# A change to a kernel

A Trainium2 kernel in raw Bass. Each change is traced through the code before it is run; then its result is given, and at the end why.

## The inputs

From the reference program:

~~~python
D_MODEL = 2048
BATCH = 1
SEQ = 512
DEPTH = 1
D_INNER = D_MODEL
GLA_WIDTH = D_INNER // 2
GLA_HEADS = 4
GLA_HEAD_V = GLA_WIDTH // GLA_HEADS
GLA_HEAD_K = GLA_HEAD_V // 2
GLA_KEY_WIDTH = GLA_HEADS * GLA_HEAD_K
GLA_LOWRANK = 16
GLA_TAU = 16.0
HGRN_WIDTH = D_INNER - GLA_WIDTH
HGRN_EXPAND = 128
HGRN_HEADS = HGRN_WIDTH // HGRN_EXPAND
HGRN_HEAD_V = HGRN_WIDTH // HGRN_HEADS
CHUNK = 64
EPS = 1e-6
SPLIT_SIZES = (GLA_KEY_WIDTH, GLA_KEY_WIDTH, GLA_WIDTH, GLA_WIDTH, GLA_LOWRANK,
               HGRN_WIDTH, HGRN_WIDTH, HGRN_WIDTH, HGRN_WIDTH)
D_PROJ = sum(SPLIT_SIZES)
kernel_name = "hymba_gla_hgrn2_parallel_layer"
_drawn_inputs = setup_inputs
def setup_inputs(seed: int = 0) -> dict:
    key = jax.random.key(seed)
    ks = jax.random.split(key, 12)
    f32 = jnp.float32
    x = jax.random.normal(ks[0], (BATCH, SEQ, D_MODEL), f32)
    norm_w = 1.0 + 0.02 * jax.random.normal(ks[1], (DEPTH, D_MODEL), f32)
    w_in = jax.random.normal(ks[2], (DEPTH, D_MODEL, D_PROJ), f32) * D_MODEL ** -0.5
    gla_w_up = jax.random.normal(ks[3], (DEPTH, GLA_LOWRANK, GLA_KEY_WIDTH), f32) * GLA_LOWRANK ** -0.5
    gla_b_up = 0.1 * jax.random.normal(ks[4], (DEPTH, GLA_KEY_WIDTH), f32)
    gla_norm_w = 1.0 + 0.02 * jax.random.normal(ks[5], (DEPTH, GLA_WIDTH), f32)
    hgrn_lb_logits = 0.5 * jax.random.normal(ks[6], (DEPTH + 1, HGRN_WIDTH), f32)
    hgrn_norm_w = 1.0 + 0.02 * jax.random.normal(ks[7], (DEPTH, HGRN_WIDTH), f32)
    w_out = jax.random.normal(ks[8], (DEPTH, D_INNER, D_MODEL), f32) * D_INNER ** -0.5
    final_norm_w = 1.0 + 0.02 * jax.random.normal(ks[9], (D_MODEL,), f32)
    return {"x": x, "norm_w": norm_w, "w_in": w_in, "gla_w_up": gla_w_up,
            "gla_b_up": gla_b_up, "gla_norm_w": gla_norm_w,
            "hgrn_lb_logits": hgrn_lb_logits, "hgrn_norm_w": hgrn_norm_w,
            "w_out": w_out, "final_norm_w": final_norm_w}
def setup_inputs(seed=0):
    import zlib
    import numpy as np
    out = dict(_drawn_inputs(seed))
    spreads = {}
    factors = {'gla_b_up': 3.589, 'gla_norm_w': 7.445, 'hgrn_norm_w': 7.912, 'final_norm_w': 2.786}
    for name, (base, spread) in spreads.items():
        noise = np.random.default_rng([zlib.crc32(name.encode()), seed]).standard_normal(out[name].shape)
        drawn = base * np.exp(spread * noise) if base else spread * noise
        out[name] = __import__('jax').numpy.asarray(drawn.astype(out[name].dtype))
    for name, factor in factors.items():
        out[name] = (out[name] * factor).astype(out[name].dtype)
    return out
~~~

## The kernel

This version passes the check below. Parts that the changes do not touch are left out, as marked.

~~~python
from contextlib import ExitStack
import concourse.bass as bass
from concourse import mybir
ALU = mybir.AluOpType
ACT = mybir.ActivationFunctionType
F32 = mybir.dt.float32
F32R = mybir.dt.float32r
U8 = mybir.dt.uint8
P = 128
T = 512
D = 2048
NT = T // P
KT = D // P
GLA_H, HG_H = 4, 8
LOWRANK = 16
TAU = 16.0
EPS = 1e-6
SCALE = float(P) ** -0.5
GW = 512
PK = 2
NP = KT // PK
RAW, SPL = 2, 4
LEAD = 3
C_GQ, C_GK, C_GV, C_GG = 0, 512, 1024, 2048
C_LR = 3072
# ... lines 26 to 35 stand in the diff
NL, PACKED = 5, 4
NEAR = 4
# ... lines 38 to 40 left out
NB, BW = 4, P // 4
# ... lines 42 to 45 left out
LN_SHIFT = 2
# ... lines 47 to 54 left out
HT = T // 2
# ... lines 56 to 58 left out
PRODUCTS = [("Z", "A11"), ("W", "A12"), ("X", "A11"), ("Y", "S1"), ("X", "S2"), ("W", "A22"), ("Y", "S4"), ("X", "S3"),
# ... lines 60 to 66 left out
WEIGHTS = [(1, "B11"), (0, "B21"), (0, "B11"), (0, "X1"), (0, "X2"), (0, "X4"), (0, "B22"), (0, "X3"),
# ... lines 68 to 72 left out
NPROD = len(PRODUCTS)
QP = 4
# ... lines 75 to 80 left out
    def __init__(self, eng, sem, i=0, per=0):
        self.eng, self.sem, self.i, self.per, self.n = eng, sem, i, per, 0
# ... lines 83 to 87 left out
def hymba_kernel(nc, x, norm_w, w_in, gla_w_up, gla_b_up, gla_norm_w, lb_logits, hgrn_norm_w, w_out,
                 final_norm_w, out):
    with ExitStack() as ctx:
        place = {}
# ... lines 92 to 96 left out
        def sem(name):
            return ctx.enter_context(nc.semaphore(name))
        h_hi = sb("h_hi", [P, KT, T], F32R)
        h_lo = sb("h_lo", [P, KT, T], F32R)
        raw = sb("raw", [P, RAW, PK, GW])
        w_hi = sb("w_hi", [P, SPL, PK, GW], F32R)
        w_lo = sb("w_lo", [P, SPL, PK, GW], F32R)
        feat = sb("feat", [P, 24, T])
        val = sb("val", [P, NT, 1024])
# ... lines 106 to 127 left out
        ident = sb("ident", [P, P])
# ... lines 129 to 133 left out
        cst = sb("cst", [P, 4])
        rsum = sb("rsum", [P, NT])
        rs = sb("rs", [P, 4 * NT])
# ... lines 137 to 150 left out
        vst_h = [nc.alloc_sbuf_tensor_at(f"vst_h{i}", [P, NT, P], F32, offset=place["val"] + i * T * 4)
                 for i in range(2)]
        sq_first = nc.alloc_sbuf_tensor_at("sq_first", [P, T], F32, offset=place["val"] + 2 * T * 4)
        kl.append(nc.alloc_sbuf_tensor_at("kl2", [P, T], F32, offset=place["val"] + 3 * T * 4))
        main = [ps(f"main{c}") for c in range(4)]
        sc = [ps("sc0"), ps("sc1")]
        po = ps("po")
# ... lines 158 to 165 stand in the diff
        junk = feat[:, 20:24, :].rearrange("p a n -> p (a n)")
        lr_raw = bcum[:, 0:KT * LOWRANK].rearrange("p (k r) -> p k r", k=KT)
        wup = ex[1]
        lr3 = sq_lo
# ... lines 170 to 177 left out
        def d_operand(name, n):
            ks, ts = slice(n * PK, (n + 1) * PK), slice(0, HT)
# ... lines 180 to 202 left out
        def stationary(name, k, a):
            ts, late = slice(a * P, (a + 1) * P), slice(HT + a * P, HT + (a + 1) * P)
            if name in ("S1", "S2", "S4"):
                j = ("S1", "S2", "S4").index(name)
                return s_hi[:, j, k, ts], s_lo[:, j, k, ts]
# ... lines 208 to 214 stand in the diff
        up_in = sem("up_in")
        raw_in = [sem(f"raw_in{s}") for s in range(RAW)]
        x2_in = [sem(f"x2_in{t}") for t in range(NT)]
        chain_in = [sem(f"chain_in{q}") for q in range(QP)]
# ... lines 219 to 230 left out
        cst_ok, ones_ok, onesr_ok = sem("cst_ok"), sem("ones_ok"), sem("onesr_ok")
        a_step, v_step, p_step = sem("a_step"), sem("v_step"), sem("p_step")
        lb_arg, z_ok, k_ok, y_fn, ysum, yrt = (sem(n) for n in ("lb_arg", "z_ok", "k_ok", "y_fn", "ysum", "yrt"))
        mid_ok, ln_ok, s_step, norm_ok = sem("mid_ok"), sem("ln_ok"), sem("s_step"), sem("norm_ok")
# ... lines 235 to 241 stand in the diff
        lrw_hi, lrw_ok, lr_ps, lr_ok = sem("lrw_hi"), sem("lrw_ok"), sem("lr_ps"), sem("lr_ok")
        lr_hi = sem("lr_hi")
        z_ps, z_abs = sem("z_ps"), sem("z_abs")
        hi_ok, lo_ok, piece_done = sem("hi_ok"), sem("lo_ok"), sem("piece_done")
        full = sem("full")
        free = [sem(f"free{c}") for c in range(4)]
# ... lines 248 to 254 stand in the diff
        lvl_ok, sc_ps, sc_ok = sem("lvl_ok"), sem("sc_ps"), sem("sc_ok")
# ... lines 256 to 294 left out
        def _(sp):
            def group(src, col, G, pieces=range(NP)):
                for p in pieces:
# ... lines 298 to 300 left out
                    if not (isinstance(n, int) and n < 2 * RAW):
                        early = RAW if isinstance(n, int) and n < 3 * RAW else 0
                        sp.wait_ge(lo_ok, n - last - early + 1)
                    rows = src[p * PK * P:(p + 1) * PK * P, bass.ds(col, GW)]
                    if isinstance(n, int) and RAW <= n < 2 * RAW:
                        sp.dma_start(first_raw[:, s, :, :], rows.rearrange("(k p) n -> p k n", p=P)).then_inc(
# ... lines 307 to 325 stand in the diff
            group(w_in, C_GK, G_A + 1)
            for d in range(ND):
                idx, q = d // QP, d % QP
                name = D_PRODUCTS[idx][2]
                if idx == 0:
                    sp.wait_ge(lo_ok, D_N + d - RAW + 1)
                    sp.dma_start(raw[:, q % RAW, :, :], weight_piece(2, name, q)).then_inc(raw_in[q % RAW], 16)
# ... lines 333 to 379 left out
        def _(pool):
            n = [0]
            def step(ins):
                n[0] += 1
                ins.then_inc(p_step, 1)
                pool.wait_ge(p_step, n[0])
# ... lines 386 to 417 left out
            pool.sem_inc(consts, 1)
            paced = [1]
# ... lines 420 to 431 stand in the diff
                    pool.wait_ge(w_copied[pair * len(XS) + j], 16 * QP)
                    if source in XS:
                        pool.wait_ge(w_added[pair * len(XS) + XS.index(source)], 16 * QP)
                    for q in range(QP):
                        pace()
                        pool.dma_start(w_sum[pair, j, q], weight_piece(pair, source, q), accum_op=ALU.add,
                                       max_dma_last_dim=4 * PK * GW).then_inc(
                            w_added[pair * len(XS) + j], 16)
        @block.tensor
        def _(pe):
            def products(p, c, tokens_stationary):
# ... lines 443 to 470 left out
                def f():
                    pe.wait_ge(kd_ok, at["H"] + 1)
                    for c in range(3):
                        mm = pe.transpose(st[:, c * P:(c + 1) * P], kd[:, c * P:(c + 1) * P], ident[:, :])
                    mm.then_inc(kT_ps, 1)
                return f
            def head_tasks(at):
# ... lines 478 to 539 left out
                if "T" in at:
                    todo.setdefault(at["T"], []).append(transposes_of(at))
                for l in range(NL):
                    todo.setdefault(at["L"][l], []).append(level(l))
                for xx in range(nx):
                    todo.setdefault(at["U"][xx], []).append(update(xx))
# ... lines 546 to 581 stand in the diff
                mm.then_inc(lr_ps, 1)
            def parameters():
                pe.wait_ge(par_in, 64)
                pe.transpose(po[:, 0:R_END], prow[0:R_END, 0:P], ident[0:R_END, 0:R_END]).then_inc(par_ps, 1)
            def decay_inputs():
                pe.wait_ge(lr_ok, 1)
# ... lines 588 to 615 stand in the diff
                hi, lo = d_operand(name, q)
                for kk in range(PK):
                    for a in range(2):
                        ts = slice(a * P, (a + 1) * P)
                        for j, (left, right) in enumerate(((hi[:, kk, ts], w_hi[:, q, kk, :]),
                                                           (hi[:, kk, ts], w_lo[:, q, kk, :]),
                                                           (lo[:, kk, ts], w_hi[:, q, kk, :]))):
                            mm = pe.matmul(d_banks[bank][a][:, :], left, right,
# ... lines 624 to 653 left out
            def hg_pair(m, more=True):
                todo = {}
                for u in range(2):
# ... lines 657 to 660 left out
                    todo = both(todo, head_tasks(hg_at(m, u) | dict(L=[z + 4, z + 4, z + 4, y + 9, y + 9], U=[z + 4],
                                                                    O=[y + 11], M=y + 14)))
# ... lines 663 to 702 left out
        def _(act):
            step = Steps(act, a_step)
            def split(G, p):
# ... lines 706 to 709 left out
                first = isinstance(G, int) and RAW <= G * NP + q < 2 * RAW
                if first:
                    act.wait_ge(first_in[q % RAW], 16)
                elif isinstance(G, int) and G * NP + q < RAW:
                    act.wait_ge(raw_in[q % RAW], 16)
                else:
# ... lines 716 to 723 stand in the diff
                        split(G, p)
                    for f in tasks.get(p, ()):
                        f()
                for c in range(4):
                    wait_bank(act, G, c)
                    take(c)
                for f in tasks.get("end", ()):
                    f()
            def head(at, q_tile):
# ... lines 733 to 742 left out
                def values():
                    for xx in range(nx):
                        to = vst[xx] if nx == 2 else vst_h[slot]
                        act.dma_start(to[:, :, :], vd[bass.ds(at["R"] + xx, 1), :, :, :].rearrange(
                            "o p c n -> p (o c) n")).then_inc(values_in(at)[xx if nx == 2 else slot], 16)
# ... lines 748 to 753 left out
                    def f():
                        e(N_ARG[l], ex[EXL[l]][:, :], ex[EXL[l]][:, :])
# ... lines 756 to 788 left out
                def rstd():
                    act.wait_ge(ms_ps, H + 1)
                    act.activation(po[:, :], po[:, :], ACT.Ln, bias=cst[:, 0:1],
                                   scale=2.0 ** -LN_SHIFT / (P * nx)).then_inc(ln_ok, 1)
                    act.wait_ge(ln_ok, H + 1)
                    act.activation(po[:, :], po[:, :], ACT.Exp, bias=cst[:, 1:2], scale=-0.5).then_inc(rstd_ok, 1)
                return dict(decay=decay, early=early, values=values, level=level, quads=quads, keys=keys, far=far, take=take, rstd=rstd)
# ... lines 796 to 844 stand in the diff
            def bounds():
                act.wait_ge(lb_arg, 1)
                step(act.activation(lbt[:, :], lbt[:, :], ACT.Exp))
# ... lines 848 to 857 stand in the diff
                for h, bank in enumerate(side):
# ... lines 859 to 866 left out
            def store(tile, scale=1.0, func=ACT.Copy):
                def f(c):
                    act.activation(feat[:, tile(c), :], main[c][:, :], func, scale=scale).then_inc(free[c], 1)
                return f
            def values_out(half, c):
                def f():
                    act.wait_ge(free[c], G_V + half + 1)
                    act.dma_start(vd[4 * half:4 * half + 4, :, c, :].rearrange("x p n -> p x n"),
# ... lines 875 to 883 stand in the diff
                        act.wait_ge(v_out, 128)
                    act.wait_ge(d_summed, d_sum(name) + n + 1)
# ... lines 886 to 894 stand in the diff
                    for a in range(2):
                        act.dma_start(vd[8 + 4 * half:12 + 4 * half, :, tile + a, :].rearrange("x p n -> p x n"),
                                      feat[:, slot + a, :].rearrange("p (x n) -> p x n", x=4)).then_inc(hi_out, 16)
                return f
            def copies(pieces, slot, bank):
                def f():
                    act.wait_ge(piece_done, D_N + pieces)
                    for a in range(2):
                        mm = act.activation(feat[:, slot + a, :], d_banks[bank][a][:, :], ACT.Copy)
                    mm.then_inc(d_copied, 1)
# ... lines 905 to 975 left out
                def f():
                    if name[0] == "S":
                        act.wait_ge(sum_ok, sum_count(name, b))
                    else:
                        for c in range(4):
                            act.wait_ge(free[c], G_E + {"A11": 0, "A12": 2, "A22": 2}[name] + b + 1)
                    value, hi, _ = operand(name, b)
                    act.activation(hi, value, ACT.Copy).then_inc(op_hi, 1)
# ... lines 984 to 999 left out
                def f():
                    act.wait_ge(taken, need + 1)
                    step(act.activation(fjunk[:, 0:cols.stop - cols.start], y[t][:, cols], ACT.Square,
                                        accum_out=rs[:, 4 * t + j:4 * t + j + 1]))
                    act.sem_inc(yss, 1)
# ... lines 1005 to 1024 left out
                def f():
                    last = rs[:, 4 * t + 2:4 * t + 3]
                    act.wait_ge(y_pre, j + 1)
                    step(act.activation(last, last, ACT.Sqrt, bias=rsum[:, t:t + 1], scale=1.0 / D))
                    act.sem_inc(yrt, 1)
                return f
            def scaled(t, j):
                def f():
                    act.wait_ge(y_fn, j + 1)
                    act.activation(y[t][:, p0], y[t][:, p0], ACT.Copy,
                                   scale=rs[:, 4 * t + 2:4 * t + 3]).then_inc(y_left, 1)
# ... lines 1036 to 1055 left out
        def _(dve):
            step = Steps(dve, v_step)
            def split(G, p):
                q = p + LEAD
                if isinstance(G, int) and G * NP + q >= G_END * NP:
# ... lines 1061 to 1069 stand in the diff
                        split(G, p)
                    for f in tasks.get(p, ()):
                        f()
                for c in range(4):
                    wait_bank(dve, G, c)
# ... lines 1075 to 1079 left out
            def head(at, q_tile, k_tile, g_tile):
# ... lines 1081 to 1218 left out
                def norm():
                    dve.wait_ge(rstd_ok, H + 1)
                    for xx in range(nx):
                        o = feat[:, q_tile + xx, :]
                        dve.scalar_tensor_tensor(out=o, in0=o, scalar=par[:, bass.ds(at["R"] + (R_GNW + xx), 1)],
                                                 in1=po[:, :], op0=ALU.mult, op1=ALU.mult).then_inc(norm_ok, 1)
                def of(f):
                    return lambda l: lambda: f(l)
                return dict(quads=quad_scale, args=args, ends=ends, early=early, norm=norm, states=states, cut=cut, arg=of(arg),
                            scale=of(scale), scores=of(scores))
            for j, v in enumerate((EPS * 2.0 ** -LN_SHIFT, -0.5 * LN_SHIFT * LN2, EPS, 1.0)):
                step(dve.memset(cst[:, j:j + 1], v))
# ... lines 1231 to 1289 stand in the diff
            step(dve.tensor_tensor(lb[:, :], l0, l1, ALU.max))
            step(dve.tensor_tensor(lbt[:, 0:HG_H], l0, lb[:, :], ALU.subtract))
            step(dve.tensor_tensor(lbt[:, HG_H:2 * HG_H], l1, lb[:, :], ALU.subtract))
            dve.sem_inc(lb_arg, 1)
# ... lines 1294 to 1301 left out
            def decays():
                for h, bank in enumerate(side):
# ... lines 1304 to 1306 left out
                    g = feat[:, T_GA + h, :]
                    step(dve.tensor_tensor(g, gdec[:, :], ex[2 + h % 2][:, :], ALU.subtract))
                    dve.sem_inc(z_ok, 1)
# ... lines 1310 to 1324 stand in the diff
                        dve.wait_ge(d_summed, d_sum(name) + n)
                    step(dve.tensor_tensor(d_t, ah, bh, sign))
                    step(dve.tensor_tensor(d_u, al, bl, sign))
                    dve.tensor_tensor(d_v[n % 2], d_t, d_u, ALU.add).then_inc(d_summed, 1)
                return f
            def d_cut(name, n):
                def f():
                    if name == "S3" and n == 0:
                        dve.wait_ge(v_out, 128)
                    dve.wait_ge(d_high, d_sum(name) + n + 1)
                    hi, lo = d_operand(name, n)
                    dve.tensor_tensor(lo, d_v[n % 2], hi, ALU.subtract).then_inc(d_low, 1)
                return f
# ... lines 1338 to 1345 stand in the diff
                    dve.wait_ge(d_copied, copied)
                    for slot, bank, sign in outs:
                        for a in range(2):
                            o = feat[:, slot + a, :]
                            mm = dve.tensor_tensor(o, o, d_banks[bank][a][:, :], sign)
                    mm.then_inc(d_out, 1)
# ... lines 1352 to 1414 left out
                def f(c):
                    dve.wait_ge(gate_ok, e * 4 + (c + 1))
                    dve.wait_ge(norm_ok, e * 4 + (c + 1) if isinstance(e, int) else 10)
                    o = feat[:, e * 4 + c, :]
                    dve.tensor_tensor(o, o, main[c][:, :], ALU.mult).then_inc(free[c], 1)
# ... lines 1420 to 1424 left out
                def f():
                    value, hi, lo = operand(name, b)
                    dve.wait_ge(op_hi, op_count(name, b))
                    dve.tensor_tensor(lo, value, hi, ALU.subtract).then_inc(op_lo, 1)
# ... lines 1429 to 1479 left out
                def f():
                    dve.wait_ge(fn_in, 16)
                    dve.wait_ge(yss, n)
                    step(dve.tensor_tensor(y[t][:, cols], y[t][:, cols], fnb[:, cols], ALU.mult))
                return f
            def pre(t, n):
                def f():
                    dve.wait_ge(yss, n)
                    a = rs[:, 4 * t:4 * t + 1]
                    if t < 2:
                        step(dve.tensor_tensor(a, a, rs[:, 4 * t + 1:4 * t + 2], ALU.add))
                    step(dve.tensor_scalar(rsum[:, t:t + 1], a, 1.0 / D, EPS, ALU.mult, ALU.add))
                    if t != 1:
                        dve.sem_inc(y_pre, 1)
# ... lines 1494 to 1500 left out
                def f():
                    dve.wait_ge(ysum, j + 1)
                    step(dve.tensor_tensor(y[t][:, cols], y[t][:, cols], fnb[:, cols], ALU.mult))
                return f
            def inverse(t, j):
                def f():
                    last = rs[:, 4 * t + 2:4 * t + 3]
                    dve.wait_ge(yrt, j + 1)
                    step(dve.reciprocal(last, last))
                    dve.sem_inc(y_fn, 1)
                return f
            def scaled(t):
                def f():
                    by = rs[:, 4 * t + 2:4 * t + 3]
                    if t < 2:
                        dve.tensor_scalar(y[t][:, pq], y_w[:, t, :], by, None, ALU.mult)
                        dve.tensor_scalar(y[t][:, p2], y[t][:, p2], by, None, ALU.mult).then_inc(yn, 1)
                    else:
                        dve.tensor_scalar(y[t][:, p1], y[t][:, p1], by, None, ALU.mult).then_inc(yn, 1)
# ... lines 1520 to 1578 left out
~~~

## The check

Each version is built for the chip and then run in the instruction-level simulator with its race detector on. The run must end, and the outputs must be finite and agree with the reference within bounds. A version can fail by a data race, a semaphore race, a deadlock, NaN or inf, wrong values, a read of memory that it has not written, or a refusal by the build. The simulator fills memory that was never written with NaN and refuses most reads of bytes that still belong to an earlier tile.

## Change 1, to the kernel above

~~~diff
--- before.py
+++ after.py
@@ -26,10 +26,8 @@
 C_HQ, C_HF, C_HI, C_HG = 3088, 4112, 5136, 6160
 G_V, G_A, G_C, G_E, G_F, G_END = 0, 2, 4, 8, 12, 16
 HP = NP // 2
-TURNED = [(0, 0), (1, 0), (0, 1), (2, 0), (3, 0), (1, 1), (2, 1), (3, 1)]
-NORMALISED = [(0, 0), (1, 0), (0, 1), (2, 0), (1, 1), (3, 0), (2, 1), (3, 1)]
 def turned(t, j):
-    return 2 * TURNED.index((t, j // 2)) + j % 2 + 1
+    return NT * j + t + 1
 LNEXP = "natural_log_exp_and_others"
 QUAD = 4
 LV = {3: 16, 4: 32, 5: 64}
@@ -158,8 +156,13 @@
         st = ps("st")
         side = [sc[0], sc[1], po, st]
         xin = feat[:, 0:16, :].rearrange("p (t a) n -> p t (a n)", t=NT)
-        nwb = feat[:, 16:20, :].rearrange("p a n -> p (a n)")
-        nrow = val[0:1, 0:2, :].rearrange("p a n -> p (a n)")
+        row = feat[:, 16, :]
+        diag = feat[:, 17, :]
+        lr_tmp = feat[0:2 * LOWRANK, 18, :]
+        nwp = feat[:, 19, 0:KT]
+        nw16 = feat[0:KT, 19, P:2 * P]
+        h_hi_f = nc.alloc_sbuf_tensor_at("h_hi_f", [P, KT, T], F32, offset=place["h_hi"])
+        h_lo_f = nc.alloc_sbuf_tensor_at("h_lo_f", [P, KT, T], F32, offset=place["h_lo"])
         first_raw = val[:, 2:4, :].rearrange("p s (k n) -> p s k n", k=PK)
         ones = kd[:, 0:P]
         sq_hi = lrw.rearrange("p k r -> p (k r)")
@@ -208,7 +211,10 @@
             kt = k + KT // 2 if name in ("A12", "A22") else k
             ts = late if name in ("A22", "S3") else ts
             return h_hi[:, kt, ts], h_lo[:, kt, ts]
-        x_in = [sem(f"x_in{t}") for t in range(NT)]
+        x_first, x_second, x_in = ([sem(f"x_{n}{t}") for t in range(NT)] for n in ("first", "second", "in"))
+        row_in, row_ps, row_ok = sem("row_in"), sem("row_ps"), sem("row_ok")
+        lr_wt, lr_tok = sem("lr_wt"), sem("lr_tok")
+        hx_ok, hs_ok, hr_hi, h_ok = sem("hx_ok"), sem("hs_ok"), sem("hr_hi"), sem("h_ok")
         nw_in = sem("nw_in")
         par_in = sem("par_in")
         lr_in = sem("lr_in")
@@ -235,7 +241,6 @@
         sc_seen, qe_ok, far_ok = sem("sc_seen"), sem("qe_ok"), sem("far_ok")
         quad_ok = sem("quad_ok")
         xss = sem("xss")
-        xn_ok = sem("xn_ok")
         xt_ps, xt_hi, xt_lo = sem("xt_ps"), sem("xt_hi"), sem("xt_lo")
         par_ps = sem("par_ps")
         lb_e = sem("lb_e")
@@ -248,7 +253,6 @@
         g_ok = sem("g_ok")
         gate_ok = sem("gate_ok")
         nb_ps, nb_ok = sem("nb_ps"), sem("nb_ok")
-        x_left, xq_ok = [sem(f"x_left{t}") for t in range(2)], sem("xq_ok")
         first_in = [sem(f"first_in{s}") for s in range(RAW)]
         arg_ok, exp_ok, kd_ok = sem("arg_ok"), sem("exp_ok"), sem("kd_ok")
         kT_ps, kT_ok = sem("kT_ps"), sem("kT_ok")
@@ -307,19 +311,19 @@
                             first_in[s], 16)
                         continue
                     sp.dma_start(raw[:, s, :, :], rows.rearrange("(k p) n -> p k n", p=P)).then_inc(raw_in[s], 16)
-            sp.dma_start(nrow, norm_w.rearrange("(o n) -> o n", o=1)).then_inc(nw_in, 16)
-            def x_tile(t):
-                sp.dma_start(xin[:, t, :], x[t * P:(t + 1) * P, :]).then_inc(x_in[t], 16)
-            def x_halves(t):
-                for a in range(2):
-                    h = slice(a * D // 2, (a + 1) * D // 2)
-                    sp.dma_start(xin[:, t, h], x[t * P:(t + 1) * P, h]).then_inc((x_left[t], x_in[t])[a], 16)
-            x_halves(0)
-            group(w_in, C_GV, G_V, range(0, 3))
-            x_halves(1)
-            group(w_in, C_GV, G_V, range(3, 4))
-            x_tile(2)
-            x_tile(3)
+            sp.dma_start(nw16, norm_w.rearrange("(k p) -> k p", p=P)).then_inc(nw_in, 16)
+            def x_columns(t, q, n, ready):
+                cols = slice(q * GW, (q + n) * GW)
+                sp.dma_start(xin[:, t, cols], x[t * P:(t + 1) * P, cols]).then_inc(ready[t], 16)
+            x_columns(0, 0, 1, x_first)
+            group(w_in, C_GV, G_V, range(0, 2))
+            for t in range(1, NT):
+                x_columns(t, 0, 1, x_first)
+            group(w_in, C_GV, G_V, range(2, 4))
+            for t in range(NT):
+                x_columns(t, 1, 1, x_second)
+            for t in range(NT):
+                x_columns(t, 2, 2, x_in)
             group(w_in, C_GV, G_V, range(4, NP))
             group(w_in, C_GV + GW, G_V + 1)
             group(w_in, C_GQ, G_A)
@@ -420,12 +424,20 @@
             def pace():
                 pool.wait_ge(piece_done, paced[0])
                 paced[0] += 1
+            def unsplit(p):
+                ks = slice(p * PK, (p + 1) * PK)
+                if p == 0:
+                    pool.wait_ge(xt_lo, KT)
+                    pool.wait_ge(xss, NT)
+                pool.tensor_tensor(feat[:, ks, :], h_hi_f[:, ks, :], h_lo_f[:, ks, :], ALU.add).then_inc(hx_ok, 1)
             for pair in (2, 0, 1):
                 if pair == 0:
                     paced[0] = D_N + ND
                 for j, (name, source) in enumerate(COPIED):
                     for q in range(QP):
                         pace()
+                        if pair == 2 and NP <= QP * j + q < 2 * NP:
+                            unsplit(QP * j + q - NP)
                         pool.dma_start(w_sum[pair, j, q], weight_piece(pair, source, q)).then_inc(
                             w_copied[pair * len(XS) + j], 16)
                 for j, (name, source) in enumerate(ADDED):
@@ -546,36 +558,41 @@
                     todo.setdefault(at["O"][xx], []).append(outputs(xx))
                 todo.setdefault(at["M"], []).append(meansq)
                 return todo
-            pe.wait_ge(ones_ok, 1)
-            pe.wait_ge(nw_in, 16)
-            for j in range(4):
-                pe.matmul(main[j][:, :], ones[0:1, :], nrow[:, j * 512:(j + 1) * 512], start=True,
-                          stop=True).then_inc(nb_ps, 1)
             pe.wait_ge(consts, 1)
-            def transposes(t, half):
-                for j in (2 * half, 2 * half + 1):
-                    if t == 0 and j == 0:
-                        pe.wait_ge(xq_ok, 1)
-                    else:
-                        pe.wait_ge(xn_ok, NORMALISED.index((t, half)) + 1)
-                    if t:
-                        pe.wait_ge(xt_lo, turned(t - 1, j))
-                    for k in range(4 * j, 4 * j + 4):
-                        mm = pe.transpose(side[j][:, (k % 4) * P:(k % 4 + 1) * P], xin[:, t, k * P:(k + 1) * P],
-                                          ident[:, :])
-                    mm.then_inc(xt_ps, 1)
-            def opening(c, pieces):
-                for p in pieces:
-                    if p == 0:
-                        pe.wait_ge(nb_ok, c + 1)
-                    pe.wait_ge(lo_ok, p + 1)
-                    pe.wait_ge(xt_lo, turned(c, p // 2))
-                    products(p, c, True)
+            def transposes(t, j):
+                n = turned(t, j)
+                bank = side[(n - 1) % 3]
+                pe.wait_ge((x_first, x_second, x_in, x_in)[j][t], 16)
+                if n > 3:
+                    pe.wait_ge(xt_lo, n - 3)
+                for k in range(4 * j, 4 * j + 4):
+                    mm = pe.transpose(bank[:, (k % 4) * P:(k % 4 + 1) * P], xin[:, t, k * P:(k + 1) * P], ident[:, :])
+                mm.then_inc(xt_ps, 1)
+            def opening(t, p):
+                pe.wait_ge(lo_ok, p + 1)
+                pe.wait_ge(xt_lo, turned(t, p // 2))
+                products(p, t, True)
+            def first_products():
+                ts = slice(0, P)
+                pe.wait_ge(xt_hi, 1)
+                pe.wait_ge(hi_ok, 1)
+                for kk in range(PK):
+                    pe.matmul(main[0][:, :], h_hi[:, kk, ts], w_hi[:, 0, kk, :], start=(kk == 0), stop=False)
+                pe.wait_ge(lo_ok, 1)
+                for kk in range(PK):
+                    pe.matmul(main[0][:, :], h_hi[:, kk, ts], w_lo[:, 0, kk, :], start=False, stop=False)
+                pe.wait_ge(xt_lo, 1)
+                for kk in range(PK):
+                    pe.matmul(main[0][:, :], h_lo[:, kk, ts], w_hi[:, 0, kk, :], start=False, stop=False)
+            def rstd_rows():
+                pe.wait_ge(row_in, 1)
+                pe.matmul(st[:, :], ones, diag, start=True, stop=True).then_inc(row_ps, 1)
             def filler(n):
                 for _ in range(n):
                     pe.matmul(po[:, 0:P], ident[:, :], ident[:, :], start=True, stop=True)
             def low_rank():
                 pe.wait_ge(lrw_ok, 1)
+                pe.wait_ge(row_ok, 1)
                 for k in range(KT):
                     pe.matmul(st[0:2 * LOWRANK, :], lrw[:, k, :], h_hi[:, k, :], start=(k == 0), stop=False)
                     mm = pe.matmul(st[0:2 * LOWRANK, :], lrw[:, k, :], h_lo[:, k, :], start=False, stop=(k == KT - 1))
@@ -588,28 +605,31 @@
                 for h, bank in enumerate(side):
                     pe.matmul(bank[:, :], wup3[0:6 * LOWRANK, h * P:(h + 1) * P], lr3[0:6 * LOWRANK, :],
                               start=True, stop=True).then_inc(z_ps, 1)
+            filler(2)
+            pe.wait_ge(nw_in, 16)
+            pe.transpose(st[:, 0:KT], nw16, ident[0:KT, 0:KT]).then_inc(nb_ps, 1)
+            filler(3)
             transposes(0, 0)
-            filler(2)
-            opening(0, (0, 1, 2))
-            transposes(1, 0)
-            opening(0, (3,))
-            opening(1, (0, 1))
-            transposes(0, 1)
-            opening(1, (2,))
-            transposes(2, 0)
-            opening(1, (3,))
-            opening(2, (0, 1))
-            transposes(3, 0)
-            transposes(1, 1)
-            opening(2, (2, 3))
-            transposes(2, 1)
-            opening(3, (0, 1))
-            transposes(3, 1)
-            opening(3, (2, 3))
-            pe.wait_ge(xt_lo, KT)
-            group(0, True, {31: [parameters]}, range(HP, NP))
+            filler(3)
+            for n in range(KT):
+                t, j = n % NT, n // NT
+                if n == 0:
+                    first_products()
+                else:
+                    opening(t, 2 * j)
+                for m in ((1, 2) if n == 0 else (n + 2,)):
+                    if m < KT:
+                        transposes(m % NT, m // NT)
+                    if m == 1:
+                        opening(t, 1)
+                if n:
+                    opening(t, 2 * j + 1)
+                if n == 9:
+                    rstd_rows()
+            pe.wait_ge(nb_ok, 1)
+            parameters()
             group(1, True, {8: [low_rank], 16: [decay_inputs]})
-            group(G_A, False)
+            group(G_A, False, before=lambda p: pe.wait_ge(h_ok, p + 1))
             group(G_A + 1, False)
             def d_piece(idx, q):
                 bank, name, _ = D_PRODUCTS[idx]
@@ -716,8 +736,14 @@
                     act.wait_ge(raw_in[q % RAW], G * (NP // RAW * 16) + extra + 16 * (q // RAW))
                 if not (isinstance(G, int) and G * NP + q < SPL):
                     act.wait_ge(piece_done, first_piece(G) + (q - SPL + 1))
-                act.activation(w_hi[:, q % SPL, :, :], (first_raw if first else raw)[:, q % RAW, :, :],
-                               ACT.Copy).then_inc(hi_ok, 1)
+                src = (first_raw if first else raw)[:, q % RAW, :, :]
+                if isinstance(G, int) and G * NP + q < 2 * NP:
+                    for kk in range(PK):
+                        k = (q % NP) * PK + kk
+                        mm = act.activation(w_hi[:, q % SPL, kk, :], src[:, kk, :], ACT.Copy, scale=nwp[:, k:k + 1])
+                    mm.then_inc(hi_ok, 1)
+                    return
+                act.activation(w_hi[:, q % SPL, :, :], src, ACT.Copy).then_inc(hi_ok, 1)
             def group(G, tasks, take, first=0):
                 for p in range(NP):
                     if p >= first:
@@ -796,49 +822,51 @@
             act.preload_act_table_set("sqrt_and_others")
             act.wait_ge(cst_ok, 1)
             def squares(t):
-                act.wait_ge(x_in[t], 16)
+                for ready in (x_first, x_second, x_in):
+                    act.wait_ge(ready[t], 16)
                 step(act.activation(junk, xin[:, t, :], ACT.Square, accum_out=rs[:, t:t + 1]))
                 step(act.activation(rs[:, t:t + 1], rs[:, t:t + 1], ACT.Sqrt, bias=cst[:, 2:3], scale=1.0 / D))
                 act.sem_inc(xss, 1)
-            def highs(t, js=range(4)):
-                for j in js:
-                    act.wait_ge(xt_ps, turned(t, j))
-                    act.activation(h_hi[:, 4 * j:4 * j + 4, t * P:(t + 1) * P],
-                                   side[j][:, :].rearrange("p (a n) -> p a n", a=4), ACT.Copy).then_inc(xt_hi, 1)
-            def half_squares(t):
-                part, whole = rs[:, 4 + t:5 + t], rs[:, t:t + 1]
-                act.wait_ge(x_left[t], 16)
-                step(act.activation(junk[:, 0:D // 2], xin[:, t, 0:D // 2], ACT.Square, accum_out=part))
-                step(act.activation(part, part, ACT.Identity, bias=cst[:, 2:3], scale=1.0 / D))
-                act.wait_ge(x_in[t], 16)
-                step(act.activation(junk[:, 0:D // 2], xin[:, t, D // 2:], ACT.Square, accum_out=whole))
-                step(act.activation(whole, whole, ACT.Sqrt, bias=part, scale=1.0 / D))
-                act.sem_inc(xss, 1)
-            half_squares(0)
+            def highs(t, j):
+                n = turned(t, j)
+                act.wait_ge(xt_ps, n)
+                act.activation(h_hi[:, 4 * j:4 * j + 4, t * P:(t + 1) * P],
+                               side[(n - 1) % 3][:, :].rearrange("p (a n) -> p a n", a=4), ACT.Copy).then_inc(xt_hi, 1)
+            highs(0, 0)
+            act.wait_ge(nb_ok, 1)
             split(0, -3)
             split(0, -2)
-            highs(0, [0, 1])
+            highs(1, 0)
             split(0, -1)
-            half_squares(1)
+            highs(2, 0)
             split(0, 0)
-            highs(1, [0, 1])
+            highs(3, 0)
+            highs(0, 1)
+            squares(0)
+            highs(1, 1)
+            squares(1)
+            highs(2, 1)
+            split(0, 1)
             squares(2)
+            highs(3, 1)
+            split(0, 2)
             squares(3)
+            highs(0, 2)
             act.dma_start(lr_raw, w_in[:, C_LR:C_LR + LOWRANK].rearrange("(k p) r -> p k r", p=P)).then_inc(lr_in, 16)
-            highs(0, [2, 3])
-            highs(2, [0, 1])
+            highs(1, 2)
+            highs(2, 2)
             for a in range(2):
                 act.dma_start(wup[a * LOWRANK:(a + 1) * LOWRANK, :], gla_w_up).then_inc(up_in, 16)
-            highs(3, [0, 1])
-            highs(1, [2, 3])
-            highs(2, [2, 3])
+            split(0, 3)
+            highs(3, 2)
+            split(0, 4)
+            for t in range(NT):
+                highs(t, 3)
             act.dma_start(prow[R_LOG:R_BUP, 0:P], lb_logits).then_inc(par_in, 16)
             act.dma_start(prow[R_BUP:R_GNW, 0:P], gla_b_up).then_inc(par_in, 16)
             act.dma_start(prow[R_GNW:R_HNW, 0:P], gla_norm_w).then_inc(par_in, 16)
             act.dma_start(prow[R_HNW:R_END, 0:P], hgrn_norm_w).then_inc(par_in, 16)
-            split(0, 1)
-            highs(3, [2, 3])
-            act.wait_ge(lr_in, 16)
+            act.wait_ge(lr_wt, 1)
             step(act.activation(lrw[:, :, 0:LOWRANK], lr_raw, ACT.Copy))
             act.sem_inc(lrw_hi, 1)
             act.preload_act_table_set(LNEXP)
@@ -848,10 +876,10 @@
                 act.sem_inc(lb_e, 1)
             def low_rank():
                 n = 2 * LOWRANK
-                act.wait_ge(lr_ps, 1)
+                act.wait_ge(lr_tok, 1)
                 act.wait_ge(up_in, 32)
-                act.activation(lr3[0:n, :], st[0:n, :], ACT.Copy)
-                act.activation(lr3[2 * n:3 * n, :], st[0:n, :], ACT.Copy)
+                act.activation(lr3[0:n, :], lr_tmp, ACT.Copy)
+                act.activation(lr3[2 * n:3 * n, :], lr_tmp, ACT.Copy)
                 act.activation(wup3[n:2 * n, :], wup[0:n, :], ACT.Copy)
                 act.activation(wup3[0:n, :], wup[0:n, :], ACT.Copy).then_inc(lr_hi, 1)
             def decays():
@@ -875,9 +903,18 @@
                                   val[:, c, half * GW:(half + 1) * GW].rearrange("p (x n) -> p x n", x=4)).then_inc(
                         v_out, 16)
                 return f
-            group(0, {}, lambda c: None, 2)
+            def scaled_high(p):
+                def f():
+                    act.wait_ge(hs_ok, p + 1)
+                    act.wait_ge(piece_done, NP + max(p + 1, 3))
+                    act.wait_ge(lr_ps, 1)
+                    ks = slice(p * PK, (p + 1) * PK)
+                    act.activation(h_hi[:, ks, :], feat[:, ks, :], ACT.Copy).then_inc(hr_hi, 1)
+                return f
+            group(0, {}, lambda c: None, 5)
             group(1, {0: [bounds], 1: [values_out(0, 0)], 2: [values_out(0, 1)], 3: [low_rank, values_out(0, 2)],
-                      4: [values_out(0, 3)], 5: [decays]}, lambda c: None)
+                      4: [values_out(0, 3), scaled_high(0)], 5: [decays, scaled_high(1)], 6: [scaled_high(2)],
+                      7: [scaled_high(3)]}, lambda c: None)
             def sum_high(name, n):
                 def f():
                     if name == "S3" and n == 0:
@@ -886,9 +923,10 @@
                     act.activation(d_operand(name, n)[0], d_v[n % 2], ACT.Copy).then_inc(d_high, 1)
                 return f
             built = [(name, n) for name in ("S1", "S2", "S3") for n in range(4)]
-            group(G_A, {p: [values_out(1, c) for c in range(4) if c == p - 1] + [sum_high(*b) for b in built[:p][-1:]]
-                        for p in range(NP)}, store(lambda c: 2 * c, SCALE))
-            group(G_A + 1, {p: [sum_high(*built[7 + p])] for p in range(5)}, store(lambda c: 2 * c + 1))
+            group(G_A, {p: [scaled_high(4 + p)] * (p < 4) + [values_out(1, c) for c in range(4) if c == p - 1]
+                        + [sum_high(*b) for b in built[:max(p - 2, 0)][-1:]] for p in range(NP)},
+                  store(lambda c: 2 * c, SCALE))
+            group(G_A + 1, {p: [sum_high(*built[5 + p])] for p in range(7)}, store(lambda c: 2 * c + 1))
             def hi_tiles(need, slot, half, tile):
                 def f():
                     act.wait_ge(d_out, need)
@@ -1061,9 +1099,16 @@
                     return
                 dve.wait_ge(hi_ok, first_piece(G) + (q + 1))
                 first = isinstance(G, int) and RAW <= G * NP + q < 2 * RAW
-                dve.tensor_tensor(w_lo[:, q % SPL, :, :], (first_raw if first else raw)[:, q % RAW, :, :],
-                                  w_hi[:, q % SPL, :, :],
-                                  ALU.subtract).then_inc(lo_ok, 1)
+                src = (first_raw if first else raw)[:, q % RAW, :, :]
+                if isinstance(G, int) and G * NP + q < 2 * NP:
+                    for kk in range(PK):
+                        k = (q % NP) * PK + kk
+                        mm = dve.scalar_tensor_tensor(out=w_lo[:, q % SPL, kk, :], in0=src[:, kk, :],
+                                                      scalar=nwp[:, k:k + 1], in1=w_hi[:, q % SPL, kk, :],
+                                                      op0=ALU.mult, op1=ALU.subtract)
+                    mm.then_inc(lo_ok, 1)
+                    return
+                dve.tensor_tensor(w_lo[:, q % SPL, :, :], src, w_hi[:, q % SPL, :, :], ALU.subtract).then_inc(lo_ok, 1)
             def group(G, tasks, take, first=0, last=NP):
                 for p in range(NP):
                     if first <= p < last:
@@ -1231,59 +1276,59 @@
             dve.sem_inc(cst_ok, 1)
             dve.wait_ge(ones_ok, 1)
             dve.tensor_copy(ones_r[:, :], ones).then_inc(onesr_ok, 1)
-            def normalise(t, half, cols=slice(0, D // 2)):
-                h = slice(half * D // 2 + cols.start, half * D // 2 + cols.stop)
-                if half == 0 and cols.start == 0:
-                    dve.wait_ge(xss, t + 1)
-                    step(dve.reciprocal(rs[:, t:t + 1], rs[:, t:t + 1]))
-                dve.scalar_tensor_tensor(out=xin[:, t, h], in0=xin[:, t, h], scalar=rs[:, t:t + 1], in1=nwb[:, h],
-                                         op0=ALU.mult, op1=ALU.mult).then_inc(
-                                             xn_ok if cols.stop == D // 2 else xq_ok, 1)
-            def lows(t, js=range(4)):
-                for j in js:
-                    dve.wait_ge(xt_hi, turned(t, j))
-                    h = (slice(None), slice(4 * j, 4 * j + 4), slice(t * P, (t + 1) * P))
-                    dve.tensor_tensor(h_lo[h], side[j][:, :].rearrange("p (a n) -> p a n", a=4), h_hi[h],
-                                      ALU.subtract).then_inc(xt_lo, 1)
-            def norm_row(j):
-                dve.wait_ge(nb_ps, j + 1)
-                dve.tensor_copy(nwb[:, j * 512:(j + 1) * 512], main[j][:, :]).then_inc(nb_ok, 1)
-            for j in range(3):
-                norm_row(j)
-            dve.wait_ge(nb_ok, 2)
-            normalise(0, 0, slice(0, 512))
-            normalise(0, 0, slice(512, D // 2))
+            def lows(t, j):
+                n = turned(t, j)
+                dve.wait_ge(xt_hi, n)
+                h = (slice(None), slice(4 * j, 4 * j + 4), slice(t * P, (t + 1) * P))
+                dve.tensor_tensor(h_lo[h], side[(n - 1) % 3][:, :].rearrange("p (a n) -> p a n", a=4), h_hi[h],
+                                  ALU.subtract).then_inc(xt_lo, 1)
+            dve.wait_ge(nb_ps, 1)
+            step(dve.tensor_copy(nwp, st[:, 0:KT]))
+            dve.sem_inc(nb_ok, 1)
+            lows(0, 0)
             split(0, -3)
-            lows(0, [0])
             split(0, -2)
-            lows(0, [1])
+            lows(1, 0)
             split(0, -1)
-            norm_row(3)
-            normalise(1, 0)
+            lows(2, 0)
             split(0, 0)
-            lows(1, [0, 1])
-            dve.wait_ge(nb_ok, 4)
-            normalise(0, 1)
-            normalise(2, 0)
-            normalise(1, 1)
-            lows(0, [2, 3])
-            lows(2, [0, 1])
-            normalise(3, 0)
-            normalise(2, 1)
-            normalise(3, 1)
-            lows(3, [0, 1])
-            lows(1, [2, 3])
-            lows(2, [2, 3])
+            lows(3, 0)
+            for t in range(3):
+                lows(t, 1)
             split(0, 1)
-            lows(3, [2, 3])
+            lows(3, 1)
+            split(0, 2)
+            lows(0, 2)
+            dve.wait_ge(xss, NT)
+            step(dve.reciprocal(rs[:, 0:NT], rs[:, 0:NT]))
+            step(dve.tensor_tensor(diag.rearrange("p (t n) -> p t n", t=NT),
+                                   ident.rearrange("p (o n) -> p o n", o=1).to_broadcast([P, NT, P]),
+                                   rs[:, 0:NT].rearrange("p (t o) -> p t o", o=1).to_broadcast([P, NT, P]), ALU.mult))
+            dve.sem_inc(row_in, 1)
+            lows(1, 2)
+            lows(2, 2)
+            split(0, 3)
+            lows(3, 2)
+            split(0, 4)
+            lows(0, 3)
+            dve.wait_ge(row_ps, 1)
+            step(dve.tensor_copy(row, st[:, :]))
+            dve.sem_inc(row_ok, 1)
+            for t in range(1, NT):
+                lows(t, 3)
+            dve.wait_ge(lr_in, 16)
+            step(dve.tensor_tensor(lr_raw, lr_raw, nwp.rearrange("p (k o) -> p k o", o=1).to_broadcast([P, KT, LOWRANK]),
+                                   ALU.mult))
+            dve.sem_inc(lr_wt, 1)
             dve.wait_ge(lrw_hi, 1)
             step(dve.tensor_tensor(lrw[:, :, LOWRANK:], lr_raw, lrw[:, :, 0:LOWRANK], ALU.subtract))
             dve.sem_inc(lrw_ok, 1)
             def values(half):
                 def f(c):
-                    dve.tensor_copy(val[:, c, bass.ds(half * GW, GW)], main[c][:, :]).then_inc(free[c], 1)
-                return f
-            group(0, {}, values(0), 2, NP - 1)
+                    dve.tensor_scalar(val[:, c, half * GW:(half + 1) * GW], main[c][:, :], rs[:, c:c + 1], None,
+                                      ALU.mult).then_inc(free[c], 1)
+                return f
+            group(0, {}, values(0), 5, NP - 1)
             dve.wait_ge(par_ps, 1)
             step(dve.tensor_copy(par[:, :], po[:, 0:R_END]))
             l0, l1 = par[:, 0:HG_H], par[:, HG_H:2 * HG_H]
@@ -1310,15 +1355,37 @@
                     step(dve.tensor_scalar(g, g, 1.0 / TAU, G_MIN, ALU.mult, ALU.max))
             def low_rank():
                 n = 2 * LOWRANK
+                dve.wait_ge(lr_ps, 1)
+                dve.wait_ge(row_ok, 1)
+                step(dve.tensor_tensor(lr_tmp, st[0:n, :], row[0:n, :], ALU.mult))
+                dve.sem_inc(lr_tok, 1)
                 dve.wait_ge(lr_hi, 1)
-                dve.tensor_tensor(lr3[n:2 * n, :], st[0:n, :], lr3[0:n, :], ALU.subtract)
+                dve.tensor_tensor(lr3[n:2 * n, :], lr_tmp, lr3[0:n, :], ALU.subtract)
                 dve.tensor_tensor(wup3[2 * n:3 * n, :], wup[0:n, :], wup3[0:n, :], ALU.subtract).then_inc(lr_ok, 1)
-            group(1, {3: [low_rank], 5: [decays]}, values(1))
+            def scale_tokens(p):
+                def f():
+                    dve.wait_ge(hx_ok, p + 1)
+                    for k in range(p * PK, (p + 1) * PK):
+                        mm = dve.scalar_tensor_tensor(out=feat[:, k, :], in0=feat[:, k, :], scalar=nwp[:, k:k + 1],
+                                                      in1=row, op0=ALU.mult, op1=ALU.mult)
+                    mm.then_inc(hs_ok, 1)
+                return f
+            def scaled_low(p):
+                def f():
+                    dve.wait_ge(hr_hi, p + 1)
+                    ks = slice(p * PK, (p + 1) * PK)
+                    dve.tensor_tensor(h_lo[:, ks, :], feat[:, ks, :], h_hi[:, ks, :], ALU.subtract).then_inc(h_ok, 1)
+                return f
+            group(1, {3: [low_rank, scale_tokens(0)], 4: [scale_tokens(1), scaled_low(0)],
+                      5: [decays, scale_tokens(2), scaled_low(1)], 6: [scale_tokens(3), scaled_low(2)],
+                      7: [scale_tokens(4), scaled_low(3)]}, values(1))
             def d_build(name, n):
                 def f():
                     plus, minus = D_SUMS[name]
                     if plus[0] == "S":
                         dve.wait_ge(d_low, d_sum(plus) + n + 1)
+                    else:
+                        dve.wait_ge(h_ok, QP + n + 1)
                     (ah, al), (bh, bl) = d_operand(plus, n), d_operand(minus, n)
                     sign = ALU.add if name == "S4" else ALU.subtract
                     if d_sum(name) + n:
@@ -1338,8 +1405,10 @@
             built = [(name, n) for name in ("S1", "S2", "S3") for n in range(4)]
             def d_steps(p):
                 return ([d_cut(*built[p - 2])] if p >= 2 else []) + [d_build(*b) for b in built[p:p + 1]]
-            group(G_A, {p: d_steps(p) for p in range(NP)}, lambda c: None)
-            group(G_A + 1, {p: d_steps(NP + p) for p in range(6)}, lambda c: None)
+            def rescale_steps(p):
+                return [scale_tokens(5 + p)] * (p < 3) + [scaled_low(4 + p)] * (p < 4)
+            group(G_A, {p: rescale_steps(p) + (d_steps(p - 2) if p >= 2 else []) for p in range(NP)}, lambda c: None)
+            group(G_A + 1, {p: d_steps(6 + p) for p in range(NP)}, lambda c: None)
             def d_take(pieces, copied, outs):
                 def f():
                     dve.wait_ge(piece_done, D_N + pieces)
~~~

### Trace

1. Hunks in order.
- `turned(t,j)` becomes `4j+t+1`.
- `nwb` and `nrow` go. New views: `row`=feat 16, `diag`=feat 17, `lr_tmp`=feat[0:32,18], `nwp`=feat[:,19,0:16], `nw16`=feat[0:16,19,128:256], and the F32 aliases `h_hi_f`, `h_lo_f`.
- New semaphores x_first, x_second, row_*, lr_wt, lr_tok, hx_ok, hs_ok, hr_hi, h_ok. xn_ok, xq_ok and x_left go.
- SP loads `nw16`, then x in three column blocks.
- Pool gains `unsplit`, writing feat 0..15.
- PE transposes raw x into side[0..2], adds `rstd_rows` into st, and runs group 0 by hand.
- ACT and DVE `split` scale the weights by `nwp` for pieces below 16.
- ACT: new start order, `scaled_high`, low rank read from `lr_tmp`.
- DVE: `diag`, `row`, values scaled by `rs`, `scale_tokens`, `scaled_low`, shifted d steps.

2. Transpose banks. n=1,2,3 use sc0, sc1, po. n=4 uses sc0 after `xt_lo >= 1`, and n=16 uses sc0 after `xt_lo >= 13`. ACT `highs` and DVE `lows` run in order n=1..16, so the counts match `turned`. `lows` waits for `xt_hi`, so two engines never share a bank. `filler(3)` writes po before n=3 on the PE. `parameters` writes po after `opening(3,7)` has waited `xt_lo >= 16`, and the last po reader is n=15. This closes.

3. The st chain. The `nw16` transpose is read by DVE after `nb_ps`. `rstd_rows` waits for `row_in`, which DVE raises after that copy. The copy to `row` waits for `row_ps`, and PE `low_rank` waits for `row_ok`. `decay_inputs` waits for `lr_ok`, which follows the stepped `lr_tmp` product. Each reuse of st is ordered.

4. The opening loop and `piece_done`. Trip n does `opening(t,2j)` and `opening(t,2j+1)`, so every tile receives pieces 0..7 in order. Piece p ends at t=3: pieces 0 and 1 at n=3, pieces 6 and 7 at n=15. The `piece_done` and `full` increments lie in `products`, which is left out.

5. Can the start deadlock?
- ACT `split(0,1)` (q=4) needs `piece_done >= 1`, from n=3, which needs `xt_lo >= 4` and `lo_ok >= 1`. Both come earlier.
- `split(0,2)` needs `piece_done >= 2`, also from n=3.
- `split(0,3)` needs 3, from n=7, which needs `xt_lo >= 8` and `lo_ok >= 3`. Both come earlier.
- `highs(3,2)` is n=12, transposed in trip 10 after `rstd_rows`. `row_in` needs `xss >= 4`, raised before ACT `highs(0,2)`, and DVE raises it before `lows(1,2)`.
- Trip 8 needs `lo_ok >= 5`, from DVE `split(0,1)`, which precedes `lows(3,1)`.
- `lr_wt` follows `lows(3,3)`, after every `highs`.
No cycle appears.

6. `unsplit` timing. `paced` starts at 1, so the pace for index i waits `piece_done >= i+1`, and `unsplit(p)` runs after `piece_done >= 9+p`. It overwrites `xin`. `xt_lo >= 16` covers the PE transposes and `xss >= 4` covers the squares. Its reads of h_lo are covered by `xt_lo`, which itself follows `xt_hi`. The length of `COPIED` is left out.

7. Is there a cycle in group 1? DVE step p first does `split(1,p)` with q=p+3. At p=3 `scale_tokens(0)` needs `piece_done >= 9`. At p=7 `scale_tokens(4)` needs 13, that is piece 12, whose `lo_ok` came at p=1. In G_A, `scale_tokens(7)` at p=2 needs 16, the end of group 1. The PE needs `h_ok >= p+1` for G_A piece p, and `scaled_low(7)` sits at DVE p=3. ACT `split(G_A,p)` with q=p+3 needs `piece_done >= 16+p`. At p=3 that is G_A piece 2, which needs `h_ok >= 3`, given in group 1. ACT `scaled_high(3)` is at p=7 of group 1, before the empty `take` loop, and DVE `scaled_low(3)` also precedes its take. All waits can be met.

8. Overwriting h_hi and h_lo. `scaled_high(p)` waits `piece_done >= 8+max(p+1,3)`, so group 1 has read k-tiles 2p and 2p+1. It waits `lr_ps` for the low-rank reads, and `hs_ok`, which follows `hx_ok`, for the Pool read. `scaled_low(p)` follows `hr_hi`. `d_build` waits `h_ok >= 4+n+1`, which covers both halves. `h_hi_f` is only read, after writes under the name `h_hi`. It comes from `alloc_sbuf_tensor_at`, and the writes are ordered by step 6. How the simulator treats the alias is not printed.

9. New lifetimes in feat. `row` (16) and `nwp` (19) are read until `scale_tokens(7)`, and tiles 0..15 until `scaled_low(7)`, both in DVE G_A p≤3.
- Does the ACT `store` to tile `2c` at the end of G_A collide? It follows `full`, and G_A piece 7 waited `h_ok >= 8`. That closes it.
- Does DVE `decays` at group 1 p=5 collide? It writes `feat[:, T_GA + h]`, and `T_GA` is left out. With q and k in tiles 0..7, a value of 20 is harmless, while 8 or 16 would not be. The printed lines do not decide it.
- The `d_t`, `d_u` and `d_v` placements are also left out. The first `d_build` is at p=2, after `scale_tokens(7)` on the same queue but before `scaled_low(7)` reads tiles 14 and 15.

10. Removed waits.
- The PE lost `wait_ge(ones_ok, 1)`. `rstd_rows` reads `ones` after `row_in`, and DVE waited `ones_ok` earlier, so the order is carried.
- `filler(2)` follows `consts`.
- ACT lost `lr_in` and waits `lr_wt`, which follows it.
- ACT `low_rank` waits `lr_tok`. The later DVE subtract waits `lr_hi`, attached to the last ACT copy.
- `nrow` left val, so `first_raw` has no new neighbour.

11. Same-engine neighbours. The two-part splits write disjoint `kk` slices. ACT reads `nwp` after `nb_ok`, and DVE after its stepped copy. `rs[:,0:4]` is stepped after the reciprocal and stays valid for `values`. ACT squares write `rs` before `xss`. The repeated `junk` writes are stepped. `scale_tokens` works in place on distinct k, and `scaled_low` reads those tiles after `hr_hi`, which follows `hs_ok`.

12. Legality. Pool touches SBUF only, in F32, with an F32 output. The two SBUF inputs of the `diag` and `scale_tokens` instructions start at partition 0. `lr_tmp` takes one PSUM input. The `rstd_rows` matmul is fp32 with N=512, one bank. All 128×512 elements of `diag` are written. The feat 19 gap 16:128 is not read through `nwp` or `nw16`.

13. Values.
- `ones.T @ diag` puts `rs[n,t]` at column `t*128+n` on every partition, which is the per-token rstd.
- V = (x·(nw⊙W))·rstd, with tokens on partitions and c equal to the tile.
- The scaling test `G*NP+q < 16` covers groups 0 and 1 only. `split(1,5)` has q=8 and value 16, so G_A weights are unscaled, matching the rescaled h.
- For G=0, q=8 gives `k=(q%8)*2+kk`, which is right.
- The low rank is scaled by nw and then by `row`. PE `low_rank` reads h before the rescale because of the `lr_ps` wait.
- d steps: G_A covers indices 0..5 and G_A+1 covers 6..13, so builds 0..11 and cuts 0..11 all run. ACT `built[:p-2][-1:]` gives 0..4 at p=3..7, then 5..11. All twelve run, each one step after its build.

14. Weighing. No printed line shows a race, a cycle or a wrong index. The riskiest new access is `scaled_high` overwriting h_hi during group 1, closed by `act.wait_ge(piece_done, NP + max(p + 1, 3))` and `act.wait_ge(lr_ps, 1)`. The open items are the unseen `T_GA` and d scratch placements and the aliases. The forecast is a pass.

Verdict before the run: it passes the check (chance of passing: 62 in 100).

### Result

The version read memory that it had not written, or went out of bounds.

~~~text
RuntimeError: Attempt to read data for sbuf tensor h_hi_f_65 (id: 62) accessed memory that's potentially conflicting with
  - h_hi (line 92, 
~~~

## Trying a fix

The message, cut after "line 92,", refuses a read of `h_hi_f_65` (id 62) because its bytes conflict with `h_hi`. The change allocates `h_hi_f` and `h_lo_f` with `alloc_sbuf_tensor_at` over `h_hi` and `h_lo`. ACT `highs` and DVE `lows` write only under the original names; nothing ever writes through the new ones. Once `xt_lo` reaches `KT` and `xss` reaches `NT`, Pool `unsplit(0)` reads `h_hi_f`, whose bytes still belong to `h_hi`. A semaphore wait cannot change that ownership, which step 8 left open. `h_lo_f` has the same slip. The repair must read the tensors that were written. Using `h_hi` and `h_lo` directly keeps the sum on Pool; DVE `d_build` already adds two such F32R operands. Older aliases such as `vst_h` are written under their own names.

~~~diff
--- before.py
+++ after.py
@@ -162,6 +162,4 @@
         nwp = feat[:, 19, 0:KT]
         nw16 = feat[0:KT, 19, P:2 * P]
-        h_hi_f = nc.alloc_sbuf_tensor_at("h_hi_f", [P, KT, T], F32, offset=place["h_hi"])
-        h_lo_f = nc.alloc_sbuf_tensor_at("h_lo_f", [P, KT, T], F32, offset=place["h_lo"])
         first_raw = val[:, 2:4, :].rearrange("p s (k n) -> p s k n", k=PK)
         ones = kd[:, 0:P]
@@ -430,5 +428,5 @@
                     pool.wait_ge(xt_lo, KT)
                     pool.wait_ge(xss, NT)
-                pool.tensor_tensor(feat[:, ks, :], h_hi_f[:, ks, :], h_lo_f[:, ks, :], ALU.add).then_inc(hx_ok, 1)
+                pool.tensor_tensor(feat[:, ks, :], h_hi[:, ks, :], h_lo[:, ks, :], ALU.add).then_inc(hx_ok, 1)
             for pair in (2, 0, 1):
                 if pair == 0:
~~~

Both reads now name the tensors that `highs` and `lows` wrote, so the ownership conflict goes, and the existing `xt_lo` wait orders them. No count or allocation grows. The new risk is F32R inputs on Pool: only DVE is shown taking them in `tensor_tensor`, so a build refusal is possible. The run had also not reached the rescaling, so the unseen `T_GA` and d scratch placements could still hide a collision. A pass is more likely than not. Chance of passing: 66 in 100.

The patched version failed with a data race.

~~~text
RaceCondition: Single-core race (core 0)
WRITE(feat) without proper synchronization with prior op READ(feat) which is DVE instruction #120, but this WRITE is only synchronized with DVE instructions through #116.
Prior Instruction I-7325 : DVE TensorScalarPtr out=[dt.float32@feat_set+7680:[[12288, 128], [1, 512]]] in=[dt.float32@feat_set+7680:[[12288, 128], [1, 512]], dt.float32@feat_set+9743:[[12288, 128], [1, 1]], dt.float32@feat_set+8192:[[12288, 128], [1, 512]]] op0=AluOpType.mult reverse0=False op1=AluOpType.mult reverse1=False apply_transpose=False is_tensor_scalar_addr=False is_scalar_tensor_tensor=True is_tensor_tensor_scan=False negate_second_output=False  update:S[hs_ok]++1
[cut]
~~~

### A second try, on top of the first

The alias refusal is gone and an ordering fault it hid shows. The printed prior read, DVE #120, uses offsets 7680, 9743 and 8192: tile 15, the `nwp` scalar for k=15 and `row`, so it is `scale_tokens(7)` in G_A at p=2. The writing instruction is cut. On DVE, #116 fits the second product of `scale_tokens(6)`, then #117 `scaled_low(5)`, #118 `split`, #119 and #120. `scaled_low(6)` waits `hr_hi >= 7`, which carries `hs_ok >= 7`, that is #116. The next writer is `d_build("S1", 0)`, whose scratch likely lies over `row` or `nwp`; its `h_ok >= 5` adds nothing later. The change placed it there, step 9 trusting the queue alone. The repair can wait for #120's own `hs_ok` increment before the first scratch write.

~~~diff
--- before.py
+++ after.py
@@ -1381,4 +1381,6 @@
                 def f():
                     plus, minus = D_SUMS[name]
+                    if name == "S1" and n == 0:
+                        dve.wait_ge(hs_ok, NP)
                     if plus[0] == "S":
                         dve.wait_ge(d_low, d_sum(plus) + n + 1)
~~~

`scale_tokens` raises `hs_ok` exactly eight times, and the eighth is issued on the same queue before this wait, so it can be met without a cycle. Waiting for `NP` covers #119 and #120, and every later scratch write follows it. The remaining risk is scratch that overlaps tiles 14 and 15, which `scaled_low(7)` still reads at p=3, or another late collision in left-out lines. The match of #116 with `hr_hi >= 7` makes a pass more likely. Chance of passing: 72 in 100.

The patched version passed the check.

The pass confirms that both direct reads and the wait suffice together; it was not run on a chip. The patch removes both reported faults and keeps the change but for the two alias names; the direct reads alter no order. The first `d_build` now waits for all of `scale_tokens` to complete. The writing instruction is cut from the message and the scratch placements are left out, so that `d_build` writes over `row` or `nwp` is inferred; the pass supports this but does not show the placement.

## Why change 1 failed

Two rules decide the case. The first comes from the check's description: most reads of bytes that still belong to another tensor are refused, whatever semaphores order them. Before the change the printed lines show no such alias over `h_hi` or `h_lo`.

The second comes from the first try's run: a compute write over bytes that an earlier instruction reads, by an instruction that does not read them itself, needs a wait or an explicit drain that covers the earlier one, even when, as the tries infer, both stand in the DVE queue. Before the change `row`, `nwp` as a view of `feat` and `scale_tokens` did not exist, so `d_build` had no such late reads to follow. The refused read had hidden this fault, because that run ended first.

By the code only the checker objects to the alias read: `xt_lo >= 16` follows every `lows`, each of which waited for its `xt_hi`, so a chip would find written data at those addresses (not run).

The trace in hindsight. Step 8 reached the first fault and left it open: "How the simulator treats the alias is not printed." That sentence is false. The check states that the simulator "refuses most reads of bytes that still belong to an earlier tile". The diff shows `h_hi_f` and `h_lo_f` only at their allocation and as inputs in `unsplit`, never as an output, which was enough to forecast the refusal. Step 6 checked only the order of those reads, and step 14 listed "the aliases" as open while forecasting a pass.

Step 9 came close to the second fault. It noted that the scratch placements are left out, then placed the first `d_build` "after `scale_tokens(7)` on the same queue". If that `d_build` is the writer, queue order did not satisfy the race detector; the patched version waits for `hs_ok` there.

Step 5 says that the input of `highs(3,2)` is "transposed in trip 10 after `rstd_rows`". That is false: `transposes(3, 2)` is m=11, issued in trip 9 before `rstd_rows`, and the first transpose after `rstd_rows` is `transposes(0, 3)` in trip 10. This slip has no part in either failure.

To carry over. When a change adds a tensor with `alloc_sbuf_tensor_at` over another tensor's bytes, find the instruction that writes under the new name before its first read. If only the old name is written, the simulator refuses most reads under the new one even when semaphores order them correctly. Where scratch may reuse bytes that an earlier instruction reads, look for a wait that covers that instruction, on the same queue too.
